# A change to a kernel

A Trainium2 kernel in raw Bass. Each change is traced through the code before it is run; then its result is given, and at the end why.

## The inputs

From the reference program:

~~~python
D_MODEL = 2048
BATCH = 1
SEQ = 256
DEPTH = 1
MIX_WIDTH = D_MODEL
DIFF_WIDTH = MIX_WIDTH // 2
MLA_WIDTH = MIX_WIDTH - DIFF_WIDTH
DIFF_HEAD_DIM = 64
DIFF_V_DIM = 2 * DIFF_HEAD_DIM
DIFF_HEADS = DIFF_WIDTH // DIFF_V_DIM
DIFF_ROT_DIM = DIFF_HEAD_DIM // 4
ROPE_THETA = 500000.0
LAMBDA_INIT_STD = 0.1
MLA_V_DIM = 128
MLA_HEADS = MLA_WIDTH // MLA_V_DIM
MLA_NOPE_DIM = 128
MLA_ROPE_DIM = 64
MLA_ROPE_THETA = 10000.0
Q_LORA_RANK = D_MODEL // 4
KV_LORA_RANK = D_MODEL // 8
D_FF = 4 * D_MODEL
Q_BLOCK = 128
NORM_EPS = 1e-6
N_MOD = 6
DIFF_Q_COLS = DIFF_HEADS * 2 * DIFF_HEAD_DIM
DIFF_K_COLS = DIFF_HEADS * 2 * DIFF_HEAD_DIM
DIFF_V_COLS = DIFF_HEADS * DIFF_V_DIM
IN_COLS = DIFF_Q_COLS + DIFF_K_COLS + DIFF_V_COLS + Q_LORA_RANK + KV_LORA_RANK + MLA_ROPE_DIM
HEAD_DIM = 128
MOBA_HEADS = 8
MOBA_BLOCK = 256
MOBA_TOPK = 3
DSA_HEADS = 8
IDX_HEADS = 16
IDX_DIM = 64
DSA_TOPK_MAX = 256
D_FF_2 = 4 * D_MODEL
ROPE_THETA_2 = 10000.0
Q_CHUNK = 32
RMS_EPS = 1e-6
def setup_inputs(seed=0):
    out = dict(first_inputs(seed))
    for name, value in second_inputs(seed + 1).items():
        if name != "x":
            out[name + "_2"] = value
    return out
def setup_inputs(seed=0):
    import zlib
    import numpy as np
    out = dict(_drawn_inputs(seed))
    spreads = {}
    factors = {'g_norm_mix': 5.476,
     'lambda_q1': 3.966,
     'lambda_k1': 5.527,
     'lambda_q2': 8.0,
     'lambda_k2': 8.0,
     'g_diff_sub': 4.765,
     'g_q_a': 8.0,
     'g_kv_a': 6.742,
     'g_norm_ffn': 2.827,
     'g_pre_mix_2': 2.905,
     'g_post_mix_2': 16.339,
     'g_pre_ffn_2': 49.662,
     'g_post_ffn_2': 89.151}
    for name, (base, spread) in spreads.items():
        noise = np.random.default_rng([zlib.crc32(name.encode()), seed]).standard_normal(out[name].shape)
        drawn = base * np.exp(spread * noise) if base else spread * noise
        out[name] = __import__('jax').numpy.asarray(drawn.astype(out[name].dtype))
    for name, factor in factors.items():
        out[name] = (out[name] * factor).astype(out[name].dtype)
    return out
~~~

## The kernel

This version passes the check below. Parts that the changes do not touch are left out, as marked.

~~~python
from contextlib import ExitStack
import numpy as np
import concourse.bass as bass
from concourse import mybir
ALU = mybir.AluOpType
ACT = mybir.ActivationFunctionType
AX = mybir.AxisListType
F32 = mybir.dt.float32
F32R = mybir.dt.float32r
I32 = mybir.dt.int32
P = 128
D = 2048
S = 256
QT = S // P
KT = D // P
EPS = 1e-6
HEADS = 8
# ... lines 18 to 58 left out
def constants():
# ... lines 60 to 81 left out
    parts = [("ident", np.eye(P)), ("ones", np.ones((P, P))), ("turn64", turn(64, 32)),
# ... lines 83 to 88 left out
    at, n = {}, 0
    for name, m in parts:
        at[name] = (n, n + m.shape[1])
        n += m.shape[1]
    return np.ascontiguousarray(np.concatenate([m for _, m in parts], 1).astype(np.float32)), at
# ... lines 94 to 103 left out
NORMS = [("mix", 16), ("qlat", 4), ("kvlat", 2), ("ffn", 16), ("final", 16), ("premix", 16), ("post", 16),
         ("preffn", 16), ("postffn", 16)]
SPLIT_NORMS = ("mix", "qlat", "kvlat", "ffn", "premix", "preffn")
def build(nc, A, out, at):
# ... lines 108 to 117 left out
    with ctx:
        def sb(name, shape, dt=F32):
            return ctx.enter_context(nc.sbuf_tensor(name, shape, dt))
        def sem(name):
            return ctx.enter_context(nc.semaphore(name))
        xT = sb("xT", [P, KT, S])
# ... lines 124 to 128 left out
        ada_ring = [sb(f"ada_ring{i}", [P, D // ADA]) for i in range(ADA)]
        cross = sb("cross", [P, 4, S])
        consts = sb("consts_sb", [P, at["inv_d"][1]])
# ... lines 132 to 138 left out
        tables = sb("tables", [P, 4, S])
        wi = sb("wi", [P, QT, IDX_HEADS])
        top8 = sb("top8", [P, QT, 8])
        work = sb("work", [P, 7, 4 * S])
# ... lines 143 to 146 left out
        ps = ctx.enter_context(nc.psum_tensor("ps", [P, 8, 512], F32))
        def const(name):
            a, b = at[name]
            return consts[:, a:b]
        ident, ones = const("ident"), const("ones")
        index_relued = [work[:, t, :].rearrange("p (j n) -> p j n", n=S) for t in range(QT)]
        scores = [work[:, 3 + t, :].rearrange("p (j n) -> p j n", n=S) for t in range(QT)]
        pT = work[:, 5:7, :].rearrange("p t (j n) -> p t j n", n=S)
        ada_acc = lambda a: work[:, 2 * a:2 * a + 2, :].rearrange("p a n -> p (a n)")
        rstd = work[:, 6, 0:S]
        rstd2 = work[:, 6, S:2 * S]
        root_tmp = work[:, 6, 2 * S:3 * S]
        silu_wide = work[:, 2, 0:32 * KT].rearrange("p (k n) -> p k n", n=32)
        mod_rows = work[:, 2, NC:2 * NC]
        block_rows = [work[:, 3, 0:NC], mod_rows]
        diff_pT = work[:, 5, :].rearrange("p (k j n) -> p k j n", k=QT, j=2)
        pair_tiles = [[ada_ring[0][:, :], ada_ring[1][:, :]], [work[:, 0, :], work[:, 1, :]],
                      [proj[:, 36 + 4 * u:40 + 4 * u, :].rearrange("p t n -> p (t n)") for u in range(2)]]
        tok = lambda k: work[:, 6, QT * k:QT * k + QT]
        diagonal = work[:, 6, 2 * S:3 * S].rearrange("p (t n) -> p t n", t=QT)
        pair_wide = work[:, 2, 0:32 * KT].rearrange("p (k n) -> p k n", n=32)
        stat_rows = work[:, 6, S:2 * S]
        head_root, head_mean, head_tmp = (work[:, 6, k * HEADS * QT:(k + 1) * HEADS * QT] for k in range(3))
        vec_rows = work[:, 5, 0:512].rearrange("p (k n) -> p k n", n=P)
        lam_rows = work[:, 5, 512:768]
        lam_work = work[:, 5, 768:1024]
        pos_i = cross[0:1, 0, :].bitcast(I32)
        pos_f = cross[0:1, 1, :]
        pos = work[:, 4, 0:S]
        ang = [work[:, 4, (1 + k) * S:(2 + k) * S] for k in range(3)]
        norm_tmp, kv_norm_tmp = proj[:, 32:48, :], proj[:, 30:32, :]
        block_tmp = proj[:, 48:56, :]
        sq_sum, sq_piece = proj[:, 48:52, :], [proj[:, 52:56, :], cross]
        stat_piece = [sq_sum, cross[:, :, :], sq_piece[0], sq_sum]
        stat_cols = ps[:, 4, S:S + 2 * QT]
        start_ring = [[proj[:, 16 + 8 * k + 4 * t:20 + 8 * k + 4 * t, :].rearrange("p t n -> p (t n)") for t in range(2)] for k in range(4)]
        start_ring += pair_tiles[0:2]
        DQ, DK, DV, QL, KL, KPE, VM, QN, QR, KN = 0, 8, 16, 24, 28, 52, 24, 32, 40, 44
        MQ, MK, MV, SQ, SK, SV, QI = 0, 8, 16, 24, 32, 40, 48
        GATE = (48, 52, 8, 12, 16, 20, 32, 36)
# ... lines 187 to 192 stand in the diff
        ada_landed = [sem(f"ada_landed{i}") for i in range(ADA)]
        hi_ready, lo_ready, weights_used = sem("hi_ready"), sem("lo_ready"), sem("weights_used")
        group_out = sem("group_out")
        squared, ff_hi, gate_exp, gate_plus, gated = (sem(n) for n in ("squared", "ff_hi", "gate_exp", "gate_plus", "gated"))
        relued = sem("relued")
        ada_used, acc_cleared, seg_reduced, mod_ready = (sem(n) for n in ("ada_used", "acc_cleared", "seg_reduced", "mod_ready"))
        wide_ready, rows_summed, rows_copied = sem("wide_ready"), sem("rows_summed"), sem("rows_copied")
        SUMMED = {seg: k + 1 for k, seg in enumerate((4, 5, 6, 7, 8, 9, 10, 11))}
        SUM_BANK = {4: 5, 5: 4, 6: 5, 7: 6, 8: 6, 9: 4, 10: 6, 11: 4}
        TURN_BANK = {4: 7, 5: 7, 6: 4, 7: 5, 8: 7, 9: 4, 10: 7, 11: 7}
        SUM_ROWS = {4: proj[:, 8:10, :], 8: proj[:, 48:50, :], 9: work[:, 0, 0:NC], 10: work[:, 0, 0:NC], 11: work[:, 2, 0:NC]}
# ... lines 204 to 207 left out
        scale_landed = [sem(f"scale_landed{i}") for i in range(6)]
        pair_landed = [sem(f"pair_landed{i}") for i in range(PAIRS)]
        vecs_turned, vecs_ready, silu_exp = (sem(n) for n in ("vecs_turned", "vecs_ready", "silu_exp"))
        lam_exp_in, lam_exp, lam_row, lam_spread, lam_ready = (sem(n) for n in ("lam_exp_in", "lam_exp", "lam_row", "lam_spread", "lam_ready"))
        pos_ready, pos_spread, pos_copied, pool_step, angle_ready, sin_ready = (
            sem(n) for n in ("pos_ready", "pos_spread", "pos_copied", "pool_step", "angle_ready", "sin_ready"))
        x_turned, x_ready = sem("x_turned"), sem("x_ready")
        dve_link = sem("dve_link")
        sq_ready, sq_added, sum_spread, normed, n_hi, acts_ready = (
            sem(n) for n in ("sq_ready", "sq_added", "sum_spread", "normed", "n_hi", "acts_ready"))
        mean_ready, root_taken = sem("mean_ready"), sem("root_taken")
        rows_block, turned_block, mods_block = sem("rows_block"), sem("turned_block"), sem("mods_block")
        y_cleared = sem("y_cleared")
        stat_copied = sem("stat_copied")
        stat_ready, stat_read, rs_diagonal, rs_spread = (sem(n) for n in ("stat_ready", "stat_read", "rs_diagonal", "rs_spread"))
        x_updated = sem("x_updated")
        shift_step, shift_roped = sem("shift_step"), sem("shift_roped")
        turned, rope_step, roped, scored, masked, row_max, neg_max, exp_done, inv_sum, second_scaled, probs_ready = (
            sem(n) for n in ("turned", "rope_step", "roped", "scored", "masked", "row_max", "neg_max", "exp_done",
                             "inv_sum", "second_scaled", "probs_ready"))
        p_turned, pT_ready, pv_done, o_stored = (sem(n) for n in ("p_turned", "pT_ready", "pv_done", "o_stored"))
        dn_sq, dn_sum, dn_diagonal, dn_spread, dn_normed, dn_hi = (
            sem(n) for n in ("dn_sq", "dn_sum", "dn_diagonal", "dn_spread", "dn_normed", "dn_hi"))
# ... lines 231 to 237 stand in the diff
        block_chunks = [(c, g) for c in range(FULL // BLOCKS) for g in range(OPEN)]
        pair_after = {(PER_BLOCK + 3 + 27 * p // 9 if p < KT - MOVED else 44 + 18 * (p - KT + MOVED) // 15): p for p in range(2 * KT - MOVED)}
        PAIRS_AHEAD = sum(n < SUM_AT for n in pair_after)
        BLOCK_ROWS = 2 * BLOCKS
        TILES = 2 * KT // BLOCKS
        tiles_after = {1: (0,), 2: (1, 2), 3: (3,), 4: (4, 5), 5: (6,), 6: (7, 8), 7: (9, 10), 8: (11, 12), 9: (13, 14, 15)}
        half_lo = (16, 18, 19, 21, 22, 24, 29, 30, 32, 33, 34, 35)
        half_sum = [proj[:, 16 + 4 * u:20 + 4 * u, :].rearrange("p t n -> p (t n)") for u in range(ADA)]
        half_tiles = [proj[:, a:a + 4, :].rearrange("p t n -> p (t n)") for a in (24, 28, 32, 48)]
        half_landed = [sem(f"half_landed{i}") for i in range(RING)]
        half_used = sem("half_used")
# ... lines 249 to 278 left out
        for name, tiles in NORMS:
# ... lines 280 to 282 left out
        for name, tiles in NORMS:
# ... lines 284 to 292 left out
        norm_tiles = dict(NORMS)
        split0, count = {}, 0
        for name, tiles in NORMS:
# ... lines 296 to 299 left out
        stat_at = {name: k for k, name in enumerate(("ffn", "final", "post", "preffn", "postffn"))}
        stat0 = {name: 4 * k for name, k in stat_at.items()}
        norm_at = {name: i for i, (name, _) in enumerate(NORMS)}
        block = ctx.enter_context(nc.Block())
        @block.sync
        def _(sp):
            def load(dst, src):
                sp.dma_start(dst, src).then_inc(consts_landed, 16)
# ... lines 308 to 318 left out
            sp.dma_start(xtok(), A["x"][0].rearrange("(t p) d -> p t d", p=P)).then_inc(x_landed, 16)
            def block_tile(b, m):
                col = (m // 8 == 0) * D + b * 2 * NC
                n = TILES * b + m
                if n >= START:
                    sp.wait_ge(ada_used, ADA * (n - START + 1))
                for t in range(2):
                    row = (2 * (m % 8) + t) * P
                    sp.dma_start(start_ring[n % START][t], w_ada[0][row:row + P, col:col + 2 * NC]).then_inc(start_landed[n % START], 16)
            def chunk(n, d, *parts):
                if n >= RAW:
                    sp.wait_ge(lo_ready, n - RAW + 1 + d)
                for dst, src in parts:
                    sp.dma_start(dst, src).then_inc(raw_landed[n % RAW], 16)
# ... lines 333 to 336 left out
            def ada_half(h):
                k, u, half = h // ADA, h % ADA, D // ADA
                if h == RING - 1:
                    sp.wait_ge(acts_ready, split_done["mix"])
                elif h < RING:
                    sp.wait_ge(ada_used, ADA * 2 * KT)
                else:
                    sp.wait_ge(half_used, h - RING + 1)
                sp.dma_start(half_tiles[h % RING], w_ada[0][k * P:(k + 1) * P, 2 * D + u * half:2 * D + (u + 1) * half])\
                    .then_inc(half_landed[h % RING], 16)
            def ada_pair(p):
                if p < PAIRS - 1:
                    sp.wait_ge(ada_used, ADA * 2 * KT)
                else:
                    last = p - PAIRS + 1
                    sp.wait_ge(ada_used, ADA * (2 * KT + last + (MOVED if last > PAIRS_AHEAD else 0)))
                seg, k, half = 2 + (p + MOVED) // KT, (p + MOVED) % KT, D // ADA
                for u in range(2):
                    sp.dma_start(pair_tiles[p % PAIRS][u], w_ada[0][k * P:(k + 1) * P, seg * D + u * half:seg * D + (u + 1) * half])\
                        .then_inc(pair_landed[p % PAIRS], 16)
            def scale_half(m):
                k, u, half = m // 2, m % 2, D // ADA
                if m < 2:
                    sp.wait_ge(ada_used, ADA * 4 * KT)
                elif m < 4:
                    sp.wait_ge(scored, 8)
                elif m < 6:
                    sp.wait_ge(pv_done, 4)
                else:
                    sp.wait_ge(ada_used, ADA * 4 * KT + m - 5)
                sp.dma_start(scale_tiles[m % 6], w_ada[0][k * P:(k + 1) * P, 4 * D + u * half:4 * D + (u + 1) * half])\
# ... lines 368 to 375 left out
            def loop(phase, w, col, pairs, per=FULL):
                n0 = first[phase][0]
                with sp.Fori(0, pairs) as i:
# ... lines 379 to 423 left out
            def feed_forward(phase, w1, w2):
                n0 = first[phase][0]
                with sp.Fori(0, QUARTERS) as q:
                    with sp.Fori(0, 2) as i:
                        groups(n0, q * (8 * FULL) + i * (2 * FULL), w1, q * D + i * (2 * NC), FULL)
                    with sp.Fori(0, 2) as i:
# ... lines 430 to 436 left out
                n = first["ki2"][0] + c
                rows = w[:, CK * c:CK * c + CK, 14 * NC:14 * NC + 80]
                chunk(n, 0, (slot(n, 144)[:, :, IDX_DIM:144], rows), (slot(n, 144)[:, :, 0:IDX_DIM], rows[:, :, 0:IDX_DIM]))
            loop("qk2b", w, 6 * NC, 2)
            groups(first["v2b"][0], 0, w, 10 * NC, FULL)
            loop("gates", w, 14 * NC + 80, 4)
            loop("moba", tiled["w_moba_out_2"], 0, 2, HALF)
            loop("dsa", tiled["w_dsa_out_2"], 0, 2, HALF)
# ... lines 445 to 451 stand in the diff
        N_CONSTS = 16 * (1 + sum(len(r) for r in VEC_ROWS) + 4 + 1)
        @block.gpsimd
        def _(pool):
            step = [0]
            def segment(n0, w, seg):
                half = D // ADA
                def tile(k, d):
                    for u in range(ADA):
                        pool.wait_ge(ada_used, ADA * (k - 1) + u + 1 + d * ADA)
                        rows = slice(0, P) if isinstance(d, int) else bass.ds(d * P + (k - n0) * P, P)
                        pool.dma_start(ada_ring[u][:, :], w[rows, seg * D + u * half:seg * D + (u + 1) * half])\
# ... lines 463 to 466 left out
            def link(ins):
                step[0] += 1
                ins.then_inc(pool_step, 1)
                pool.wait_ge(pool_step, step[0])
# ... lines 471 to 478 left out
            for k, inv in enumerate(("inv_m", "inv_d")):
                link(nc.gpsimd.tensor_scalar(ang[0], pos, const(inv), None, ALU.mult))
                for s, lead in enumerate((0.25, 0.0)):
                    a = tables[:, 2 * k + s, :]
                    link(nc.gpsimd.tensor_scalar(ang[1], ang[0], 1 / TWO_PI, lead, ALU.mult, ALU.add))
                    link(nc.gpsimd.tensor_scalar(ang[1], ang[1], MAGIC, None, ALU.add))
                    link(nc.gpsimd.tensor_scalar(ang[1], ang[1], -MAGIC, None, ALU.add))
                    src = ang[0]
                    for c in (c1, c2, c3):
                        link(nc.gpsimd.tensor_scalar(ang[2], ang[1], -c, None, ALU.mult))
                        link(nc.gpsimd.tensor_tensor(a, src, ang[2], ALU.add))
                        src = a
                    link(nc.gpsimd.tensor_scalar(a, a, lead * TWO_PI, EDGE, ALU.add, ALU.min))
# ... lines 492 to 495 left out
            for s in range(5, 2 * N_MOD):
# ... lines 497 to 502 left out
                if s == 11:
                    pool.wait_ge(x_updated, 8)
# ... lines 505 to 509 left out
        def _(act):
            def split_chunk(n, d=0):
# ... lines 512 to 516 left out
                nc.scalar.activation(hi[n % SPLIT][:, :], raw[n % RAW][:, :], ACT.Copy).then_inc(hi_ready, 1)
            def group(n, g, per=FULL, d=0, dg=0, kind="plain", up=0, dup=0, tile=None, batches={}, after={}):
# ... lines 519 to 524 left out
                if kind == "up":
                    act.wait_ge(acts_ready, split_done["ffn" if up < 4 * QUARTERS else "preffn"])
                    act.wait_ge(squared, up + 1 + dup)
                    nc.scalar.activation(f_acts[:, tile, 0:S], cross[:, :, :], ACT.Copy).then_inc(ff_hi, 1)
# ... lines 529 to 554 left out
            def copy_stats(name):
                act.wait_ge(stat_read, stat0[name] + 4)
                nc.scalar.activation(stat_rows, ps[:, 4, 0:S], ACT.Copy).then_inc(stat_copied, 1)
            def warm_root():
                nc.scalar.activation(work[:, 6, 1000:1002], ones[:, 0:2], ACT.Sqrt)
# ... lines 560 to 569 left out
            def root(dst, mean):
                roots[0] += 1
                act.wait_ge(mean_ready, roots[0])
# ... lines 573 to 575 left out
            def norm_split(name, tile0=0, shift=None, tmp=norm_tmp):
                for q, (a, b) in enumerate(pieces_of(name)):
                    act.wait_ge(normed, split0[name] + q + 1)
                    if shift is None:
                        nc.scalar.activation(acts[:, tile0 + a:tile0 + b, 0:S], tmp[:, a:b, :], ACT.Copy).then_inc(n_hi, 1)
# ... lines 581 to 590 left out
            for t in range(QT):
                for q in range(4):
                    act.wait_ge(x_turned, 4 * t + q + 1)
                    nc.scalar.activation(xT[:, 4 * q:4 * q + 4, t * P:(t + 1) * P],
                                         ps[:, 4 * t + q, :].rearrange("p (j n) -> p j n", n=P), ACT.Copy).then_inc(x_ready, 1)
            act.wait_ge(x_ready, 4 * QT)
            for q in range(4):
                square("mix", q, xT)
            norm_root()
            def copy_rows(seg):
                act.wait_ge(ada_used, ADA * KT * (seg + 1))
                act.wait_ge(turned_block, BLOCK_ROWS) if seg == 2 else act.wait_ge(seg_reduced, seg - 2)
                nc.scalar.activation(mod_rows, ps[:, 6, :], ACT.Copy).then_inc(rows_copied, 1)
            def copy_block(i):
# ... lines 605 to 607 left out
                nc.scalar.activation(block_rows[i % 2], ps[:, 6 + i % 2, :], ACT.Copy).then_inc(rows_block, 1)
# ... lines 609 to 634 left out
            nc.scalar.activation(tables[:, :, :], tables[:, :, :], ACT.Sin).then_inc(sin_ready, 1)
# ... lines 636 to 643 left out
            def diff_pT_copy(i, t):
                act.wait_ge(p_turned, 2 * i + t + 1)
                nc.scalar.activation(diff_pT[:, :, :, t * P:(t + 1) * P],
                                     ps[:, (7, 4)[t], :].rearrange("p (k j n) -> p k j n", k=QT, j=2), ACT.Copy).then_inc(pT_ready, 1)
# ... lines 648 to 659 left out
            def copy_sums(*segs):
                for seg in segs:
                    act.wait_ge(rows_summed, SUMMED[seg])
                    nc.scalar.activation(SUM_ROWS[seg], ps[:, SUM_BANK[seg], :], ACT.Copy).then_inc(rows_copied, 1)
# ... lines 664 to 668 left out
            group(n0 + FULL, g0 + 1, after=diff_step(1, {3: lambda: copy_rows(2)}))
# ... lines 670 to 674 left out
            def last_diff():
                diff_store(3)
                copy_rows(3)
            def head_squares():
                act.wait_ge(o_stored, 4)
                for h in range(2):
                    nc.scalar.activation(work[:, h, :], proj[:, DQ + 4 * h:DQ + 4 * h + 4, :], ACT.Square).then_inc(dn_sq, 1)
            def head_hi():
                for h in range(2):
                    act.wait_ge(dn_normed, h + 1)
                    nc.scalar.activation(acts[:, 4 * h:4 * h + 4, 0:S], work[:, 4 + h, :].rearrange("p (j n) -> p j n", n=S), ACT.Copy).then_inc(dn_hi, 1)
# ... lines 686 to 700 left out
            def mla_pT_copy(i, t):
                act.wait_ge(p_turned, MLA0 + 2 * i + t + 1)
                nc.scalar.activation(pT[:, :, :, t * P:(t + 1) * P], mla_banks(i, t).rearrange("p k (j n) -> p k j n", n=P), ACT.Copy)\
                    .then_inc(pT_ready, 1)
            def mla_hi(i):
                act.wait_ge(pv_done, KINDS["mla"][0] + i + 1)
                nc.scalar.activation(acts[:, 8 + 4 * i:12 + 4 * i, 0:S], mla_out(i), ACT.Copy).then_inc(o_hi, 1)
# ... lines 708 to 714 left out
            def step_pT_copy(i, t):
                act.wait_ge(p_turned, 2 * (STEP0 + i) + t + 1)
                nc.scalar.activation(pT[:, 0:t + 1, :, t * P:(t + 1) * P],
                                     step_banks(i, t)[:, 0:t + 1, :].rearrange("p k (j n) -> p k j n", n=P), ACT.Copy).then_inc(pT_ready, 1)
            def step_store(i):
                act.wait_ge(pv_done, STEP0 + i + 1)
                nc.scalar.activation(proj[:, QUERY[i]:QUERY[i] + 4, :], step_out(i), ACT.Copy).then_inc(o_stored, 1)
# ... lines 722 to 724 left out
            def heads_hi(i):
                act.wait_ge(weights_used, first["moba"][0] - FULL + 2 * i + 2)
                act.wait_ge(o_stored, 4 + i + 1)
                nc.scalar.activation(acts[:, 4 * i:4 * i + 4, 0:S], proj[:, QUERY[i]:QUERY[i] + 4, :], ACT.Copy).then_inc(o_hi, 1)
            def gated_hi(q):
# ... lines 730 to 732 left out
                nc.scalar.activation(acts[:, 4 * q:4 * q + 4, 0:S], proj[:, GATE[q]:GATE[q] + 4, :], ACT.Copy).then_inc(o_hi, 1)
            def output_square(q):
                act.wait_ge(group_out, first["out1"][1] + OUT1[out1_done[q]][0] + 1)
                piece_square("ffn", q, xT)
# ... lines 737 to 749 left out
            root(tok(0), tok(1))
            act.wait_ge(mod_ready, 3)
            norm_split("ffn", shift=3)
            def feed_forward(phase, up0, name, src):
# ... lines 754 to 765 left out
                if phase == "ff1":
                    for u in range(4):
                        group(n0 + (8 * e + u) * FULL, g0 + 8 * e + u, kind="up", up=up0 + 4 * e + u, tile=slice(4 * u, 4 * u + 4),
# ... lines 769 to 772 left out
            feed_forward("ff1", 0, "final", xT)
            copy_stats("final")
            root(tok(0), tok(1))
            root(tok(3), tok(1))
# ... lines 777 to 801 left out
                n0, g0 = first[phase]
                for q in range(4):
                    hooks = {1: lambda: heads_hi(3)} if phase == "moba" and q == 0 else {}
                    if phase == "dsa" and q:
                        hooks = {2: lambda q=q: gated_hi(q - 1)}
                    group(n0 + q * HALF, g0 + q, HALF, after=hooks)
            gated_hi(3)
            squared_groups("o2", "post", y, warm=True)
# ... lines 810 to 829 stand in the diff
            V = nc.vector
            def link(ins):
                links[0] += 1
                ins.then_inc(dve_link, 1)
                dve.wait_ge(dve_link, links[0])
            def split_chunk(n, d=0):
                if n >= END:
                    return
# ... lines 838 to 840 left out
            def ada(u, n, place, d=0, dcol=None):
                col = n % KT + KT * (n // KT >= N_MOD)
                col = silu[:, bass.ds((d if dcol is None else dcol) + col, 1)]
                part = work[:, bass.ds(place + u, 1), :]
                dve.wait_ge(ada_landed[u], 16 * (n - 5 * KT + 1) + d * 16)
                dve.wait_ge(ada_used, ADA * (n - 1) + u + 1 + d * ADA)
                V.scalar_tensor_tensor(part, ada_ring[u][:, :].unsqueeze(1), col, part, ALU.mult, ALU.add).then_inc(ada_used, 1)
# ... lines 848 to 852 left out
            def finish_row(seg):
                dve.wait_ge(seg_reduced, seg - 1)
                b = VEC["b_ada"] + seg * KT
                V.tensor_tensor(mods[:, seg * KT:(seg + 1) * KT].rearrange("p (j c) -> p j c", c=4),
                                ps[:, TURN_BANK.get(seg, 7), :].rearrange("p (c j n) -> p n j c", c=4, j=4)[:, 0],
                                vecs[:, b:b + KT].rearrange("p (j c) -> p j c", c=4), ALU.add).then_inc(mod_ready, 1)
# ... lines 859 to 883 left out
            def residual(tiles, gate):
                def run(left):
                    for j, tile in enumerate(tiles):
                        last = V.scalar_tensor_tensor(xT[:, tile, :], left[:, j, :], mod(gate, tile), xT[:, tile, :], ALU.mult, ALU.add)
# ... lines 888 to 898 left out
            def down(tile):
                def run(left):
                    V.tensor_tensor(y[:, tile, :], y[:, tile, :], left, ALU.add).then_inc(group_out, 1)
                return run
            def gates(tile, k):
                def run(left):
                    dve.wait_ge(gate_exp, k + 1)
                    V.tensor_scalar(cross[:, :, :], cross[:, :, :], 1.0, None, ALU.add).then_inc(gate_plus, 1)
# ... lines 907 to 913 left out
            def add_gated(tile, other, k):
                def run(left):
# ... lines 916 to 918 left out
                    V.tensor_tensor(proj[:, tile, :], proj[:, tile, :], cross[:, :, :], ALU.add).then_inc(group_out, 1)
# ... lines 920 to 922 left out
            def add_squares(name, q):
                dve.wait_ge(sq_ready, piece0[name] + q + 1)
                if q:
                    if adds0[name] + q > 1:
                        dve.wait_ge(sq_added, adds0[name] + q - 1)
                    V.tensor_tensor(sq_sum, sq_sum, sq_piece[q % 2][:, :, :], ALU.add).then_inc(sq_added, 1)
            def root(name, bank=4):
                dve.wait_ge(sum_spread, norm_at[name] + 1)
                inverse_root(ps[:, bank, 0:S], 1.0 / (norm_tiles[name] * P), rstd, rstd2, root_tmp)
            roots = [0]
            def inverse_root(total, share, dst, mean, tmp):
                roots[0] += 1
                V.tensor_scalar(mean, total, share, EPS, ALU.mult, ALU.add).then_inc(mean_ready, 1)
                dve.wait_ge(root_taken, roots[0])
                link(V.reciprocal(dst, dst))
                dve.wait_ge(mean_ready, roots[0])
                link(V.scalar_tensor_tensor(tmp, mean, -0.5, dst, ALU.mult, ALU.mult))
                link(V.tensor_tensor(tmp, tmp, dst, ALU.mult))
                link(V.scalar_tensor_tensor(dst, tmp, 1.5, dst, ALU.add, ALU.mult))
            spreads = [0]
            def spread_root(col):
                if spreads[0]:
                    dve.wait_ge(rs_spread, spreads[0])
                spreads[0] += 1
                V.tensor_tensor(diagonal, ident.unsqueeze(1).to_broadcast([P, QT, P]), col.unsqueeze(2).to_broadcast([P, QT, P]), ALU.mult)\
                    .then_inc(rs_diagonal, 1)
# ... lines 949 to 956 left out
            def norm_split(name, src, scale, shift, r):
                pieces, p0 = pieces_of(name), split0[name]
                def low(q):
                    a, b = pieces[q]
                    dve.wait_ge(n_hi, p0 + q + 1)
                    for t in range(a, b):
                        last = V.scalar_tensor_tensor(acts[:, t, S:2 * S], norm_tmp[:, t, :], shift(t),
                                                      acts[:, t, 0:S].bitcast(F32), ALU.add, ALU.subtract)
# ... lines 965 to 974 left out
            def scale_cols(k, g, seg):
                link(V.scalar_tensor_tensor(cols[:, k, :], mods[:, seg * KT:(seg + 1) * KT], 1.0, vecs[:, VEC[g]:VEC[g] + KT],
                                            ALU.add, ALU.mult))
# ... lines 978 to 981 left out
            def rope(x, cos, sin, bank=4):
# ... lines 983 to 989 left out
                V.tensor_tensor(x, x, cross[:, 0:n, :], ALU.add).then_inc(roped, 1)
                dve.wait_ge(roped, k + 1)
            shifts = [0]
            def rope_shifted(x, cos, sin, half):
# ... lines 994 to 1003 left out
                V.tensor_tensor(x, x, cross[:, 0:n, :], ALU.add).then_inc(shift_roped, 1)
# ... lines 1005 to 1011 left out
            V.tensor_reduce(lam_work[0:1, 128:130], lam_work[0:1, 0:128].rearrange("p (a n) -> p a n", a=2), AX.X, ALU.add).then_inc(lam_exp_in, 1)
# ... lines 1013 to 1021 left out
            V.tensor_scalar(lam_work[0:1, 133:134], lam_work[0:1, 132:133], -LAMBDA_INIT, None, ALU.add).then_inc(lam_row, 1)
# ... lines 1023 to 1029 left out
            def finish_block(i):
                dve.wait_ge(turned_block, i + 1)
                at = (i % 2 == 0) * KT + 8 * (i // 2)
                ins = V.tensor_tensor(mods[:, at:at + 8], ps[:, 6 + i % 2, 0:8], vecs[:, VEC["b_ada"] + at:VEC["b_ada"] + at + 8], ALU.add)
# ... lines 1034 to 1053 left out
            def ada_half(h):
# ... lines 1055 to 1059 left out
                else:
                    dve.wait_ge(half_used, h - 1)
                    V.scalar_tensor_tensor(part, tile, col, part, ALU.mult, ALU.add).then_inc(half_used, 1)
# ... lines 1063 to 1160 left out
            def scale_ada(m):
# ... lines 1162 to 1167 left out
                else:
                    V.scalar_tensor_tensor(part, tile, col, part, ALU.mult, ALU.add).then_inc(ada_used, 1)
# ... lines 1170 to 1211 left out
            def step_max(i, t):
# ... lines 1213 to 1217 left out
                V.tensor_tensor(scores[t][:, :, 0:k], step_banks(i, t).rearrange("p b (j n) -> p (b j) n", n=S)[:, :, 0:k], spread(mask, 4), ALU.add).then_inc(masked, 1)
# ... lines 1219 to 1275 left out
            dve.wait_ge(stat_ready, stat_at["ffn"] + 1)
            inverse_root(stat_cols[:, 0:QT], 1.0 / D, tok(0), tok(1), tok(2))
            spread_root(tok(0))
            dve.wait_ge(mod_ready, 3)
            dve.wait_ge(rs_spread, 1)
            norm_split("ffn", xT, ffn_scale[0], lambda t: mod(3, t), ps[:, 5, 0:S])
# ... lines 1282 to 1304 left out
            def middle_segments():
# ... lines 1306 to 1309 left out
                premix.append(scale_cols(2, "g_pre_mix_2", 7))
                link(V.tensor_tensor(cols[:, 2, :], cols[:, 2, :], vecs[:, VEC["g_final"]:VEC["g_final"] + KT], ALU.mult))
                g_final = vecs[:, VEC["g_final"]:VEC["g_final"] + KT].unsqueeze(2).to_broadcast([P, KT, 16])
                V.memset(pair_wide[:, :, 0:16], 1.0)
                link(V.tensor_tensor(pair_wide[:, :, 16:32], g_final, g_final, ALU.mult))
# ... lines 1315 to 1323 left out
            for u in range(4):
                group(n0 + (8 * e + u) * FULL, g0 + 8 * e + u, out=up(slice(4 * u, 4 * u + 4), 4 * e + u, 0),
                      after=gate_halves(u, {} if u else {5: middle_segments}))
            def add_partial(q):
                for t in range(4 * q, 4 * q + 4):
                    last = V.scalar_tensor_tensor(xT[:, t, :], y[:, t, :], mod(5, t), xT[:, t, :], ALU.mult, ALU.add)
                link(last)
            squared_groups("ff1", "final", 8 * e + 4, lambda q: (), lambda q: residual(range(4 * q, 4 * q + 4), 5),
                           lambda q: gate_halves(4 + q, {5: lambda: add_partial(q)}))
            dve.wait_ge(stat_ready, stat_at["final"] + 1)
            sums = stat_cols.rearrange("p (t a) -> p t a", a=2)
            inverse_root(sums[:, :, 0], 1.0 / D, tok(0), tok(1), tok(2))
            link(V.tensor_tensor(tok(4), tok(0), tok(0), ALU.mult))
            link(V.tensor_tensor(tok(4), tok(4), sums[:, :, 1], ALU.mult))
            inverse_root(tok(4), 1.0 / D, tok(3), tok(1), tok(2))
            link(V.tensor_tensor(tok(3), tok(3), tok(0), ALU.mult))
            spread_root(tok(3))
            dve.wait_ge(rs_spread, 2)
            spread_root(tok(0))
            norm_split("premix", xT, premix[0], lambda t: mod(6, t), ps[:, 5, 0:S])
            dve.wait_ge(acts_ready, split_done["premix"])
            dve.wait_ge(rs_spread, 3)
            def final_update(q):
                def run():
                    for t in range(4 * q, 4 * q + 4):
                        last = V.scalar_tensor_tensor(xT[:, t, :], xT[:, t, :], vec("g_final", t), ps[:, 4, 0:S], ALU.mult, ALU.mult)
                    last.then_inc(x_updated, 1)
                return run
            causal = [const("causal")[:, t * S:(t + 1) * S] for t in range(QT)]
            index = [tables[:, t, :] for t in range(QT)]
            def index_sum(b):
# ... lines 1355 to 1357 left out
                for j in range(4):
# ... lines 1359 to 1361 left out
                    V.scalar_tensor_tensor(score, index_relued[b % 2][:, j, 0:reach(t)], wi[:, t, h:h + 1], score,
                                           ALU.mult, ALU.add).then_inc(ix_summed, 1)
# ... lines 1364 to 1382 left out
            def index_keys(left):
                V.tensor_copy(tables[:, 3, :], left[:, 0, :])
                V.tensor_scalar(tables[0:IDX_HEADS, 2, :], left[0:IDX_HEADS, 2, :], IDX_SCALE, None, ALU.mult).then_inc(group_out, 1)
            group(n0, g0, tiles=3, out=index_keys, middle=lambda: rope_shifted(proj[:, QI + 4:QI + 8, :], cos64, sin64, 32))
            def start_index():
                rope_shifted(tables[:, 3:4, :], cos64, sin64, 32)
# ... lines 1389 to 1391 left out
                for t in range(QT):
                    link(V.tensor_scalar(index[t][:, 0:reach(t)], causal[t][:, 0:reach(t)], NEG_INDEX / NEG, None, ALU.mult))
# ... lines 1394 to 1399 left out
            for g in range(2 * STEPS):
# ... lines 1401 to 1410 left out
                group(n0 + g * FULL, g0 + g, out=gates(slice(GATE[g], GATE[g] + 4), g), after=hooks)
            n0, g0 = first["moba"]
            for q in range(4):
                group(n0 + q * HALF, g0 + q, HALF, out=times_gate(slice(GATE[q], GATE[q] + 4)), adas=[(10 * KT + q, 4, 0)],
                      after={2: lambda: heads_low(3)} if q == 0 else {})
            n0, g0 = first["dsa"]
            for q in range(4):
                group(n0 + q * HALF, g0 + q, HALF, out=add_gated(slice(GATE[q], GATE[q] + 4), slice(GATE[4 + q], GATE[4 + q] + 4), q),
                      adas=[(10 * KT + 4 + q, 4, 0)], after={3: lambda q=q: gated_low(q - 1)} if q else {})
            gated_low(3)
            def post_cols(g, seg, k):
                link(V.tensor_tensor(cols[:, k, :], mods[:, seg * KT:(seg + 1) * KT], vecs[:, VEC[g]:VEC[g] + KT], ALU.mult))
            def scale_piece(name, g, q, k):
                dve.wait_ge(sq_ready, piece0[name] + q + 1)
# ... lines 1425 to 1431 stand in the diff
                spread_root(tok(0))
                dve.wait_ge(rs_spread, spreads[0])
                for q in range(4):
                    tile = slice(4 * q, 4 * q + 4)
                    link(V.tensor_tensor(y[:, tile, :], y[:, tile, :], spread(ps[:, bank, 0:S], 4), ALU.mult))
                    V.tensor_tensor(xT[:, tile, :], xT[:, tile, :], y[:, tile, :], ALU.add).then_inc(x_updated, 1)
            post_cols("g_post_mix_2", 8, 3)
            g0 = first["o2"][1]
            def output_after(q):
                hooks = {4: lambda: scale_piece("post", g0 + q - 1, q - 1, 3)} if q else {}
# ... lines 1442 to 1444 left out
            squared_groups("o2", "post", 0, lambda q: [(10 * KT + 8 + (0, 3, 5)[q] + k, 4, 0) for k in range((3, 2, 2)[q])] if q < 3 else (),
                           lambda q: plain(y[:, 4 * q:4 * q + 4, :]), output_after)
            scale_piece("post", g0 + 3, 3, 3)
            post("post", 5)
# ... lines 1449 to 1451 left out
            dve.wait_ge(stat_ready, stat_at["preffn"] + 1)
            inverse_root(stat_cols[:, 0:QT], 1.0 / D, tok(0), tok(1), tok(2))
            spread_root(tok(0))
            dve.wait_ge(rs_spread, spreads[0])
            norm_split("preffn", xT, scale, lambda t: mod(9, t), ps[:, 5, S:2 * S])
# ... lines 1457 to 1464 left out
            def last_segment():
                finish_row(11)
                dve.wait_ge(mod_ready, 10)
                post_cols("g_post_ffn_2", 11, 5)
            def down_after(q):
                hooks = {4: lambda: scale_piece("postffn", g0 + 8 * e + 4 + q - 1, q - 1, 5)} if q else {}
                if q == 1:
                    hooks[0] = last_segment
# ... lines 1473 to 1479 stand in the diff
            def idle_products(n, bank=0):
                for _ in range(n):
                    M(ps[:, bank, :], ident, consts[:, 0:NC], start=True, stop=True)
            def line_pad(waits):
                for _ in range(waits):
                    pe.wait_ge(consts_landed, N_CONSTS)
            def free(g, dg=0):
                if g >= 2:
# ... lines 1488 to 1492 left out
            def group(n, g, per=FULL, d=0, dg=0, src=acts, tile0=0, width=NC, places=(0, 1, 2, 3), fresh=None, middle=None, batches={},
# ... lines 1494 to 1496 left out
                for c in range(per):
# ... lines 1498 to 1501 left out
                    for t in range(CK):
# ... lines 1503 to 1505 left out
                        for j, at in enumerate(places):
                            js = slice(j * P, min((j + 1) * P, width))
                            last = product(h[:, t, js], l[:, t, js], src[:, tile0 + k, :], out[0:js.stop - js.start, at, :],
                                           k == 0 and at % 2 == 0, k == CK * per - 1 and (at % 2 == 1 or at + 1 not in places))
# ... lines 1510 to 1567 left out
            def turn_sums(*segs, ready=None):
                pe.wait_ge(rows_copied, 2 + SUMMED[segs[-1]])
                pe.wait_ge(mod_ready, ready or segs[0] - 2)
                for seg in segs:
                    for c in range(4):
                        last = nc.tensor.transpose(ps[:, TURN_BANK[seg], c * P:(c + 1) * P], SUM_ROWS[seg][:, c * P:(c + 1) * P], ident)
# ... lines 1574 to 1586 left out
            for k, rows in enumerate(VEC_ROWS):
                m = sum(r for _, r in rows)
                last = nc.tensor.transpose(ps[:, 0, n:n + m], vec_rows[0:m, k, :], ident[0:m, 0:m])
# ... lines 1590 to 1599 left out
            for t in range(QT):
                for q in range(4):
                    for j in range(4):
                        last = nc.tensor.transpose(ps[:, 4 * t + q, j * P:(j + 1) * P], xtok()[:, t, (4 * q + j) * P:(4 * q + j + 1) * P], ident)
# ... lines 1604 to 1741 left out
            def head_sums():
                for h in range(2):
                    pe.wait_ge(dn_sq, h + 1)
                    for c in range(HEADS * QT // 2):
                        at = h * HEADS * QT // 2 + c
# ... lines 1747 to 1794 left out
            def gather_stats(name):
                width = 2 if name == "final" else 1
                pe.wait_ge(stat_copied, stat_at[name] + 1)
# ... lines 1798 to 1800 left out
                last.then_inc(stat_ready, 1)
# ... lines 1802 to 1841 left out
            for p, (g, q, c) in enumerate(OUT1):
# ... lines 1843 to 1851 left out
                for t in range(CK):
                    k = CK * c + t
                    for j in range(4):
                        js = slice(j * P, (j + 1) * P)
# ... lines 1856 to 1860 left out
            def step_scores(i, t):
# ... lines 1862 to 1871 left out
                for j in range(4):
                    at = (j // 2) * S
                    last = M(b[:, j % 2, at:at + reach(t)], proj[:, QUERY[i] + j, t * P:(t + 1) * P], proj[:, KEYS[i] + j, 0:reach(t)],
                             start=True, stop=True)
                last.then_inc(scored, 1)
            def step_turn(i, t):
                pe.wait_ge(probs_ready, 2 * (STEP0 + i) + t + 1)
                b = step_banks(i, t)
                for kt in range(t + 1):
                    for j in range(4):
                        last = nc.tensor.transpose(b[:, kt, j * P:(j + 1) * P], scores[t][:, PLACE[j], kt * P:(kt + 1) * P], ident)
# ... lines 1883 to 1892 left out
            def step_hooks(i):
                def at_0():
                    if i == 0:
                        pe.wait_ge(x_updated, 4)
# ... lines 1897 to 1901 left out
            def spread_root(out):
                spreads[0] += 1
                pe.wait_ge(rs_diagonal, spreads[0])
                M(out, ones, diagonal.rearrange("p t n -> p (t n)"), start=True, stop=True).then_inc(rs_spread, 1)
            idle_products(4)
# ... lines 1907 to 1909 left out
            idle_products(2)
            line_pad(32)
            spread_root(ps[:, 5, 0:S])
            idle_products(3)
            line_pad(32)
            def idle_turns():
                for j in range(4):
                    nc.tensor.transpose(ps[:, 7, j * P:(j + 1) * P], ident, ident)
# ... lines 1918 to 1942 left out
            idle_products(5)
            piece_stats("final", 3)
            gather_stats("final")
            idle_products(4)
            spread_root(ps[:, 5, 0:S])
            spread_root(ps[:, 4, 0:S])
            def index_batch(b):
# ... lines 1950 to 1954 left out
                for j in range(4):
                    h = h0 + j
                    r = slice(IDX_DIM * (h % 2), IDX_DIM * (h % 2 + 1))
                    at = (j // 2) * S
                    last = M(ps[:, 6 + j % 2, at:at + reach(t)], proj[r, QI + h // 2, t * P:(t + 1) * P], tables[r, 3, 0:reach(t)],
# ... lines 1960 to 1975 left out
            def start_index():
                pe.wait_ge(group_out, first["ki2"][1] + 1)
                for t in range(QT):
                    last = nc.tensor.transpose(ps[:, 6, t * IDX_HEADS:(t + 1) * IDX_HEADS], tables[0:IDX_HEADS, 2, t * P:(t + 1) * P],
                                               ident[0:IDX_HEADS, 0:IDX_HEADS])
# ... lines 1981 to 1990 left out
            loop("dsa", 2, HALF, 8, fresh={0: (o_split, 6), 4: (o_split, 7)})
            n0, g0 = first["o2"]
            for q in range(4):
                group(n0 + FULL * q, g0 + q, fresh={4 * b: (o_split, 8 + b) for b in range(4)} if q == 0 else None,
                      after={4: lambda: piece_stats("post", q - 1)} if q else {})
            idle_products(3, 2)
            piece_stats("post", 3)
            gather_stats("post")
# ... lines 1999 to 2024 stand in the diff
        "g_pre_ffn_2", "g_post_ffn_2", "w_ff1_2", "w_ff2_2"]
def kernel(**inputs):
    import concourse.bacc as bacc
    from concourse.bass_utils import run_bass_kernel_spmd
    nc = bacc.Bacc("TRN2", target_bir_lowering=False, num_devices=1)
    arrays, aps = {}, {}
    table, at = constants()
# ... lines 2032 to 2036 left out
    out = nc.dram_tensor("out", (1, S, D), F32, kind="ExternalOutput").ap()
    build(nc, aps, out, at)
    r = run_bass_kernel_spmd(nc, [arrays], core_ids=[0])
    return r.results[0]["out"]
~~~

## The check

Each version is built for the chip and then run in the instruction-level simulator with its race detector on. The run must end, and the outputs must be finite and agree with the reference within bounds. A version can fail by a data race, a semaphore race, a deadlock, NaN or inf, wrong values, a read of memory that it has not written, or a refusal by the build. The simulator fills memory that was never written with NaN and refuses most reads of bytes that still belong to an earlier tile. The race detector takes semaphore waits and drains, with what follows from them, as order. Queue order serves between TensorE's matmuls and transposes, except in the row-tile case below; on another engine it does not order a compute instruction's write after an earlier compute instruction's read, whatever the distance. It also counts as data races, when nothing orders them, two engines on one PSUM bank and 32-partition quadrant, reads included; two matmuls from different row tiles of one tiling mode into one bank and quadrant; and two Pool instructions in which different Q7 cores both read or both write the same 16 partitions, the cores being counted from each operand's start partition. A wait on an engine's compute instruction covers its earlier compute instructions. Most reads of SBUF or PSUM bytes last written under another tensor's name are refused, padding included.

## Change 1, to the kernel above

~~~diff
--- before.py
+++ after.py
@@ -187,6 +187,12 @@
         vtok = lambda tile: proj[:, tile:tile + 8, :].rearrange("p (t a) n -> p t (a n)", t=QT)
         xtok = lambda: proj[:, 0:16, :].rearrange("p (t a) n -> p t (a n)", t=QT)
         out_tok = proj[:, 16:32, :].rearrange("p (t a) n -> p t (a n)", t=QT)
+        x_rows = [work[:, 3 + q, :].rearrange("p (t n) -> p t n", t=QT) for q in range(3)]
+        x_rows.append(tables[:, :, :].rearrange("p (t a) n -> p t (a n)", t=QT))
+        ROOTS = len(NORMS) + 1
+        END_BANK = ((0, 1), (5, 6), (7, 2), (3, 4))
+        def x_bank(q, t):
+            return ps[:, 2 * (q % 2) + t, :]
         consts_landed, x_landed, out_stored = sem("consts_landed"), sem("x_landed"), sem("out_stored")
         raw_landed = [sem(f"raw_landed{i}") for i in range(RAW)]
         start_landed = [sem(f"start_landed{i}") for i in range(START)]
@@ -231,7 +237,8 @@
         o_hi, o_split = sem("o_hi"), sem("o_split")
         wi_turned, wi_copied, ix_scored, ix_relu, ix_summed = (
             sem(n) for n in ("wi_turned", "wi_copied", "ix_scored", "ix_relu", "ix_summed"))
-        y_turned, y_copied = sem("y_turned"), sem("y_copied")
+        x_rows_turned, x_rows_copied = sem("x_rows_turned"), sem("x_rows_copied")
+        y_scaled, y_turned, out_ready = sem("y_scaled"), sem("y_turned"), sem("out_ready")
         PARTS = {first[p][0] + c: k for p, k in (("kvlat", 2), ("qb", 4), ("ki2", 2)) for c in range(FULL)}
         FIRST = OPEN * FULL
         PER_BLOCK = FIRST // BLOCKS
@@ -445,7 +452,7 @@
             loop("o2", tiled["w_o_2"], 0, 2)
             feed_forward("ff2", tiled["w_ff1_2"], tiled["w_ff2_2"])
             for q in range(4):
-                sp.wait_ge(y_copied, QT * (q + 1))
+                sp.wait_ge(out_ready, QT * (q + 1))
                 sp.dma_start(out[0][:, q * NC:(q + 1) * NC].rearrange("(t p) n -> p t n", p=P), out_tok[:, :, q * NC:(q + 1) * NC])\
                     .then_inc(out_stored, 16)
             sp.wait_ge(out_stored, 16 * 4)
@@ -810,20 +817,26 @@
             copy_stats("post")
             root(tok(0), tok(1))
             copy_sums(10)
+            def copy_rows(q, t):
+                act.wait_ge(x_rows_turned, QT * q + t + 1)
+                nc.scalar.activation(x_rows[q][:, t, :], x_bank(q, t), ACT.Copy).then_inc(x_rows_copied, 1)
             for q in range(4):
                 act.wait_ge(x_updated, 4 + q + 1)
                 piece_square("preffn", q, xT)
+                if q < 2:
+                    copy_rows(q, 0)
+                    copy_rows(q, 1)
             copy_stats("preffn")
+            copy_rows(2, 0)
             root(tok(0), tok(1))
+            copy_rows(2, 1)
+            copy_rows(3, 0)
+            copy_rows(3, 1)
             act.wait_ge(mod_ready, 9)
             norm_split("preffn", shift=9)
             feed_forward("ff2", 4 * QUARTERS, "postffn", y)
             copy_stats("postffn")
             root(tok(0), tok(1))
-            for q in range(4):
-                for t in range(QT):
-                    act.wait_ge(y_turned, QT * q + t + 1)
-                    nc.scalar.activation(out_tok[:, t, q * 512:(q + 1) * 512], ps[:, 4 * t + q, :], ACT.Copy).then_inc(y_copied, 1)
         @block.vector
         def _(dve):
             links = [0]
@@ -1425,7 +1438,10 @@
                 dve.wait_ge(group_out, g + 1)
                 for t in range(4 * q, 4 * q + 4):
                     last = V.tensor_scalar(y[:, t, :], y[:, t, :], cols[:, k, t:t + 1], None, ALU.mult)
-                link(last)
+                if name == "postffn":
+                    last.then_inc(y_scaled, 1)
+                else:
+                    link(last)
             def post(name, bank):
                 dve.wait_ge(stat_ready, stat_at[name] + 1)
                 inverse_root(stat_cols[:, 0:QT], 1.0 / D, tok(0), tok(1), tok(2))
@@ -1473,7 +1489,14 @@
                 return hooks
             squared_groups("ff2", "postffn", 8 * e + 4, lambda q: (), lambda q: down(slice(4 * q, 4 * q + 4)), down_after)
             scale_piece("postffn", g0 + 8 * e + 7, 3, 5)
-            post("postffn", 7)
+            dve.wait_ge(stat_ready, stat_at["postffn"] + 1)
+            inverse_root(stat_cols[:, 0:QT], 1.0 / D, tok(0), tok(1), tok(2))
+            for q in range(4):
+                at = slice(q * 512, (q + 1) * 512)
+                for t in range(QT):
+                    dve.wait_ge(y_turned, QT * q + t + 1)
+                    V.scalar_tensor_tensor(out_tok[:, t, at], ps[:, END_BANK[q][t], :], tok(0)[:, t:t + 1], x_rows[q][:, t, :], ALU.mult, ALU.add)\
+                        .then_inc(out_ready, 1)
         @block.tensor
         def _(pe):
             M = nc.tensor.matmul
@@ -1999,26 +2022,42 @@
             idle_products(2, 2)
             spread_root(ps[:, 5, 0:S])
             sum_rows(10, 2)
+            def turn_x(q, t):
+                if q > 1:
+                    pe.wait_ge(x_rows_copied, QT * (q - 2) + t + 1)
+                for j in range(4):
+                    last = nc.tensor.transpose(x_bank(q, t)[:, j * P:(j + 1) * P], xT[:, 4 * q + j, t * P:(t + 1) * P], ident)
+                last.then_inc(x_rows_turned, 1)
             for q in range(4):
-                idle_products(1, 2)
+                pe.wait_ge(x_updated, 4 + q + 1)
+                turn_x(q, 0)
+                if q < 3:
+                    turn_x(q, 1)
                 piece_stats("preffn", q)
                 if q == 0:
                     turn_sums(10)
             gather_stats("preffn")
-            idle_products(2, 2)
+            turn_x(3, 1)
+            idle_products(1, 6)
             spread_root(ps[:, 5, S:2 * S])
-            idle_products(1, 2)
+            idle_products(1, 6)
+            pe.wait_ge(x_rows_copied, QT * 4)
             feed_forward("ff2", "preffn", lambda q: {4: lambda: piece_stats("postffn", q - 1)} if q
                          else {3: lambda: sum_rows(11, 0), 6: lambda: turn_sums(11)})
+            def turn_y(q, t):
+                for j in range(4):
+                    last = nc.tensor.transpose(ps[:, END_BANK[q][t], j * P:(j + 1) * P], y[:, 4 * q + j, t * P:(t + 1) * P], ident)
+                last.then_inc(y_turned, 1)
+            pe.wait_ge(y_scaled, 3)
+            for q, t in ((0, 0), (0, 1), (1, 0), (1, 1), (2, 0)):
+                turn_y(q, t)
             piece_stats("postffn", 3)
+            turn_y(2, 1)
             gather_stats("postffn")
-            spread_root(ps[:, 7, 0:S])
-            for q in range(4):
-                pe.wait_ge(x_updated, 8 + q + 1)
-                for t in range(QT):
-                    for j in range(4):
-                        last = nc.tensor.transpose(ps[:, 4 * t + q, j * P:(j + 1) * P], xT[:, 4 * q + j, t * P:(t + 1) * P], ident)
-                    last.then_inc(y_turned, 1)
+            pe.wait_ge(y_scaled, 4)
+            turn_y(3, 0)
+            pe.wait_ge(mean_ready, ROOTS)
+            turn_y(3, 1)
 _INS = ["x", "c", "positions", "w_ada", "b_ada", "g_norm_mix", "w_in", "lambda_q1", "lambda_k1", "lambda_q2", "lambda_k2",
         "g_diff_sub", "g_q_a", "w_q_b", "g_kv_a", "w_kv_b", "w_out", "g_norm_ffn", "w_ff1", "w_ff2", "g_final", "c_2",
         "w_ada_2", "b_ada_2", "g_pre_mix_2", "g_post_mix_2", "w_in_2", "w_moba_out_2", "w_dsa_out_2", "w_o_2",
~~~

### Trace

1. Hunks in order.
 - Views: `x_rows` (work rows 3, 4, 5 and `tables`), `ROOTS` = 10, `END_BANK`, `x_bank` (banks 0-3).
 - Semaphores: `y_copied` goes; `x_rows_turned`, `x_rows_copied`, `y_scaled`, `out_ready` come.
 - SP: the output DMA waits on `out_ready`.
 - ACT: eight `copy_rows(q, t)` around the preffn squares; the final output copies go.
 - DVE `scale_piece`: for `postffn`, `y_scaled` replaces the link.
 - DVE tail: `post("postffn", 7)` becomes a root plus eight fused multiply-adds from PSUM into `out_tok`.
 - PE: `turn_x` in the preffn part, idle products moved to bank 6, `turn_y` in `END_BANK`, the last spread removed.

2. Shapes of `x_rows`. A work row has 4*S = 1024 floats, viewed as 2 x 512. `tables` is [P,4,256], viewed as `p t (a n)` with t=2, a=2, which is again 2 x 512. `x_bank(q,t)` is one 512-float bank. All agree.

3. Are work rows 3, 4, 5 still needed when ACT writes them? Segment 10 accumulates at place 4, i.e. rows 4 and 5, and `sum_rows(10, 2)` is issued on PE ahead of every `turn_x`. ACT waits for `x_rows_turned`, which a later PE instruction raises, and the Trainium skill says matmuls complete in program order. Row 3 and `tables` were last used by the attention and index steps; PE's wait on `x_updated` of 5 or more covers the earlier DVE work. Segment 11 is summed by `sum_rows(11, 0)`, whose second argument points to rows 0 and 1 by `ada_acc`. The body of `sum_rows` is left out, but nothing printed clashes.

4. Does the `turn_x` / `copy_rows` chain end? PE order is 00, 01, 10, 11, 20, 21, 30, then 31 after `gather_stats`. ACT order is the same. `turn_x(2,0)` waits for 1 copy, `turn_x(2,1)` for 2, `turn_x(3,0)` for 3 and `turn_x(3,1)` for 4. Copies 1 to 4 sit in ACT's q<2 trips, before square 2, so ACT reaches them needing only turns 1 to 4. `copy_stats("preffn")` needs the four `piece_stats`, none of which needs copy 5. `copy_rows(2,0)` needs turn 5, already issued. The root between the copies needs DVE after `gather_stats`. Turn 8 comes after `gather_stats` and needs only copy 4. `pe.wait_ge(x_rows_copied, QT * 4)` is reached after the spread, so there is no cycle.

5. Banks in that part: q=0 uses 0 and 1, q=1 uses 2 and 3, q=2 uses 0 and 1 again after the copies, q=3 uses 2 and 3. The o2 groups have been drained by DVE before `x_updated` 5. Idle products move to bank 6, whose last reader is `copy_sums(10)`; `turn_sums(10)` waited for that through `rows_copied`. Closed.

6. Does `mean_ready` reach 10? Roots: mix, qlat, kvlat, the head root, ffn, two for final (the second serves premix), post, preffn, postffn. That is 10, assuming the left-out head normalisation calls `inverse_root` once, as its `head_mean` and `head_tmp` tiles suggest. So `pe.wait_ge(mean_ready, ROOTS)` clears after DVE has read `stat_cols`, and bank 4 is then free for `turn_y(3,1)`.

7. Do the end banks collide with the last ff2 group? A group's four places are 256 floats wide, two per bank by `at % 2 == 0`, so it takes two banks. `free` acts from `g >= 2`, so there are two slots. Other uses (4 to 7 for stats, spreads, sums and turns) leave banks 0-1 and 2-3 as the slots. The slot expression itself is left out, so the parity must come from printed lines.

8. After the last ff1 group, PE runs `idle_products(5)`, which writes bank 0 with no printed wait on DVE's drain of that group. So the last ff1 group cannot lie in bank 0; its slot is banks 2-3. After the last o2 group PE runs `idle_products(3, 2)`, writing bank 2 before `piece_stats("post", 3)`. So the last o2 group cannot lie in bank 2; its slot is banks 0-1. Both follow because the version before the change passes.

9. Does the parity really flip between them? The second half's projection has 14 column groups of 512 (gates begin at `14 * NC + 80`), one `ki2` group, 8 gate groups, 4 moba and 4 dsa: 31, odd. The last ff1 group is `g0 + 8 * e + 7` and the last o2 group is 31 + 4 = 35 later. That is odd, so the slot flips, in agreement with step 8.

10. The last ff2 group is `g0 + 8 * e + 7`, with ff2's g0 four past o2's. It is 4 + 8e + 4 groups after o2's last, an even distance, so it has the same slot as o2's last: banks 0 and 1.

11. The new PE tail after that group: `pe.wait_ge(y_scaled, 3)`, then `turn_y` for (0,0) and (0,1), which write `END_BANK[0]` = banks 0 and 1. What does `y_scaled` 3 prove? The increments come from `scale_piece("postffn", ..., q - 1, 5)`, hung by `down_after(q)` at chunk 4 of group q. The third is the scaling of piece 2, run in the middle of DVE's work on group q=3, before DVE's `down` drains that group: `V.tensor_tensor(y[:, tile, :], y[:, tile, :], left, ALU.add).then_inc(group_out, 1)`. Piece 3 is scaled only by the call after `squared_groups`, which makes `y_scaled` 4.

12. Is there another wait between? The group's own `after` hook is `piece_stats("postffn", 2)`, which concerns piece 2. `piece_stats("postffn", 3)`, which would bring the last drain in through ACT's square, stands after the five `turn_y` calls. So transposes into banks 0 and 1 are issued straight behind the last products there, with nothing ordering them after DVE's read of `left`. A TensorE write and a VectorE read on one bank and quadrant are unordered, and the Trainium skill says the hardware neither arbitrates nor stalls there. The sums of the last down group may also be overwritten before DVE reads them.

13. The rest of the end banks. Banks 5 and 6: the preffn spread was read before the ff2 groups, and bank 6 held idle output. Bank 7: `finish_row(11)` read it in the q=1 hook, covered by `y_scaled` 3. Banks 2 and 3 belong to group q=2, already drained. `turn_y(3,0)` waits for `y_scaled` 4.

14. DVE tail: each `scalar_tensor_tensor` has one PSUM tensor input, one SBUF tensor and a pointer scalar, which is legal. `tok(0)` is linked by `inverse_root`. `x_rows` was complete before ff2, because PE waited for 8 copies and `y_turned` carries that on. `out_tok` (proj 16-32) was already written while y was being read in the earlier version. `out_ready` reaches 8 in the order SP waits.

15. Forecast: the fault is step 12. Banks 0 and 1 are retransposed while the last down group still waits there for DVE. The missing order holds on every schedule, so the race detector should report a PSUM data race; wrong values would be the consequence. The slot parity is an inference, supported both by the idle-product banks and by the group count.

Verdict before the run: it fails with a data race (chance of passing: 9 in 100).

### Result

The version failed with a data race.

~~~text
PsumBankConflict: PSUM bank conflict (core 0): DVE READ(ps) and the earlier PE WRITE(ps) both use PSUM bank 0, partitions 0-31, and nothing orders them: the earlier instruction is PE instruction #20967 and engine DVE is only synchronized with PE instructions through #20963.
Prior Instruction I-22260 :  PE Matmult out=[dt.float32@ps_set+384:[[4096, 128], [1, 128]]] in=[dt.float32@consts_sb_set:[[2054, 128], [1, 128]], dt.float32@y_set+768:[[4096, 128], [1, 128]]] start_tensor_calc=True stop_tensor_calc=True is_transpose=True tile_size=(128, 128) tile_position=(0, 0)  update:S[y_turned]++1
Current Instruction I-8348 : DVE TensorTensor wait:S[weights_used]>=868 out=[dt.float32@y_set+3072:[[4096, 128], [1, 1024]]] in=[dt.float32@y_set+3072:[[4096, 128], [1, 1024]], dt.float32@ps_set:[[4096, 128], [1, 1024]]] op=AluOpType.add  update:S[group_out]++1
~~~

## Trying a fix

Step 12 found this: the DVE `TensorTensor` is the last `down`, reading banks 0 and 1; PE #20967 ends `turn_y(0, 0)`, while DVE is synchronized only through #20963. `END_BANK` must give early turns banks 2 and 3, leaving 0 and 1 for later turns.

~~~diff
--- before.py
+++ after.py
@@ -191,5 +191,5 @@
         x_rows.append(tables[:, :, :].rearrange("p (t a) n -> p t (a n)", t=QT))
         ROOTS = len(NORMS) + 1
-        END_BANK = ((0, 1), (5, 6), (7, 2), (3, 4))
+        END_BANK = ((2, 3), (5, 6), (7, 0), (1, 4))
         def x_bank(q, t):
             return ps[:, 2 * (q % 2) + t, :]
~~~

The five early turns use banks 2, 3, 5, 6 and 7; `y_scaled` 3 proves that group 2 has left banks 2 and 3. Bank 0 is written after `piece_stats("postffn", 3)`, which likely carries the last drain through the square of that piece, and bank 1 after `y_scaled` 4. DVE reads through the same table, so counts stay. The remaining risks are that left-out wait and a tail fault hidden until now, such as the root count of 10. Chance of passing: 88 in 100.

The patched version passed the check.

The patch cures the fault: only the banks change, so the five early turns keep their place and no wait is added. The run, which was not on a chip, shows no race left in the tail. That `piece_stats("postffn", 3)` carries the last drain before bank 0 is written was a guess, marked likely, at a left-out body; the run shows the order without showing which wait gives it.

## Why change 1 failed

A count of scaled pieces frees only the banks of groups drained before it is raised. Before the change, every end turn waited for `x_updated` of 9 or more, which DVE raised in `post("postffn", 7)`, behind all its drains.

By the Trainium skill's PSUM page, colliding reads on a chip mostly get wrong data and the run ends in an error; the undrained sums could also be overwritten (not run).

The trace in hindsight. Steps 11 and 12 decided it and hold: `y_scaled` 3 is piece 2's scaling, and the two accesses named there are the ones that collided.

The slot of the last ff2 group rested on left-out lines. Steps 8 to 10 inferred it from the idle products and the group count, and the message settles it.

Step 6's ten roots assumed that the left-out head normalisation makes one. The patched version keeps `ROOTS` and ends, so there are at least ten; it shows no race on bank 4, which a wait met too early could leave.

To carry over. When transposes are moved ahead of the drain of the last matmul group, find which banks that group occupies. A transpose into one of them must be ordered after that group's own read, and a semaphore value raised after an earlier piece's read does not give that order. A transpose into a bank whose earlier accesses are already ordered before it need not wait for that read, as the patch shows.
